# A change to a kernel

A Trainium2 kernel in raw Bass. Each change is traced through the code before it is run; then its result is given, and at the end why.

## The inputs

From the reference program:

~~~python
D_MODEL = 2048
BATCH = 1
SEQ = 512
DEPTH = 1
GRID_W = 64
CTX_LEN = 256
MLA_HEADS = 8
MLA_NOPE = 128
MLA_ROPE = 64
MLA_V = 128
Q_LORA = 512
KV_LORA = 256
ROPE_THETA = 10000.0
Q_BLOCK = 128
ML_HEADS = 4
ML_QK = 128
ML_V = 256
ML_INNER = ML_HEADS * ML_V
ML_CONV = 3
CHUNK = 64
N_GATES = 4 * ML_HEADS
D_FF = 5632
FFN_CONV = 3
MIX_WIDTH = MLA_HEADS * MLA_V + ML_INNER
OFF_CKV = Q_LORA
OFF_KR = Q_LORA + KV_LORA
OFF_U = OFF_KR + MLA_ROPE
OFF_V = OFF_U + ML_INNER
OFF_O = OFF_V + ML_INNER
OFF_G = OFF_O + ML_INNER
IN_COLS = OFF_G + N_GATES
ALPHA = (2.0 * DEPTH) ** 0.25
BETA = (8.0 * DEPTH) ** -0.25
EPS = 1e-6
N_MOD = 6
kernel_name = "hybrid_mla_mlstm_convffn_dit"
~~~

The reference program's inputs, by name, type and shape:

~~~text
x: float32 [1, 512, 2048]
c: float32 [1, 2048]
ctx: float32 [1, 256, 2048]
c_ctx: float32 [2048]
w_ada: float32 [1, 2048, 12288]
b_ada: float32 [1, 12288]
w_in: float32 [1, 2048, 3920]
g_q: float32 [1, 512]
w_uq: float32 [1, 512, 1536]
g_kv: float32 [1, 256]
w_ukv: float32 [1, 256, 2048]
ml_conv_w: float32 [1, 3, 1024]
ml_conv_b: float32 [1, 1024]
w_mq: float32 [1, 4, 256, 128]
w_mk: float32 [1, 4, 256, 128]
b_gate: float32 [1, 16]
g_hn: float32 [1, 4, 256]
w_out: float32 [1, 2048, 2048]
ln1_g: float32 [1, 2048]
ln1_b: float32 [1, 2048]
w_up: float32 [1, 2048, 11264]
ffn_conv_w: float32 [1, 3, 5632]
ffn_conv_b: float32 [1, 5632]
w_down: float32 [1, 5632, 2048]
ln2_g: float32 [1, 2048]
ln2_b: float32 [1, 2048]
~~~

## The kernel

This version passes the check below. Parts that the changes do not touch are left out, as marked.

~~~python
from contextlib import ExitStack
import numpy as np
import concourse.bass as bass
from concourse import mybir
F32 = mybir.dt.float32
F32R = mybir.dt.float32r
ALU = mybir.AluOpType
ACT = mybir.ActivationFunctionType
AX = mybir.AxisListType
P = 128
D = 2048
KT = D // P
LAT = 512
CTX = 256
TOK = CTX + LAT
GRID_W = 64
HEADS = 8
NOPE = 128
ROPE = 64
VD = 128
QD = NOPE + ROPE
Q_LORA = 512
KV_LORA = 256
QK = 4
KVK = 2
ML_HEADS = 4
# ... lines 27 to 39 left out
TB = TOK // P
LB = LAT // P
CB = CTX // P
ALPHA = 2.0 ** 0.25
EPS = 1e-6
ATT_SCALE = float(QD) ** -0.5
# ... lines 46 to 48 left out
V_GQ = 96
V_GKV = 100
# ... lines 51 to 58 left out
C_SWAP = 0
C_KDUP = 128
C_KSWAP = 256
C_COS = 384
C_SIN = C_COS + LAT
# ... lines 64 to 88 left out
    return c, np.eye(P, dtype=np.float32)
# ... lines 90 to 93 left out
        self.eng, self.sem, self.n = eng, sem, 0
    def at(self, value):
        self.n = value
    def after(self, ins):
        ins.then_inc(self.sem, 1)
        self.n = self.n + 1
        self.eng.wait_ge(self.sem, self.n)
# ... lines 101 to 112 left out
def load_and_modulate(nc, io, sb, sem, psum):
    ident, ones, vecs, cT, modT = sb["ident"], sb["ones"], sb["vecs"], sb["cT"], sb["modT"]
    ps = psum["all"]
# ... lines 116 to 125 left out
    w_in = [sem(f"a_w_in{s}") for s in range(4)]
    zeroed = sem("a_zeroed")
    silu_done = sem("a_silu_done")
    turned = sem("a_turned")
    turned_kept = sem("a_turned_kept")
# ... lines 131 to 139 left out
    def rows(ap):
        return ap.rearrange("(r p) -> r p", p=P)
    block = nc.Block()
    with block as block:
        @block.sync
        def _(sp):
# ... lines 146 to 163 left out
            for b in range(TB):
                src = io["ctx"][0, b * P:(b + 1) * P, :] if b < CB else io["x"][0, (b - CB) * P:(b - CB + 1) * P, :]
# ... lines 166 to 186 left out
        def _(dve):
            own = Chain(dve, dve_own)
# ... lines 189 to 196 left out
            for b in range(2):
                last = nc.vector.tensor_tensor(modT[:, :, b], mt[:, :, b], vecs[:, V_ADA:V_ADA + 32], ALU.add)
# ... lines 199 to 248 left out
def project_in(nc, io, sb, sem, psum):
    vecs, cT, ones = sb["vecs"], sb["cT"], sb["ones"]
    ps = psum["all"]
    hT_hi, hT_lo, zq, zkv, krg = sb["hT_hi"], sb["hT_lo"], sb["zq"], sb["zkv"], sb["krg"]
    scratch = io["scratch"]
    def at(name, shape, dtype, kb):
        return nc.alloc_sbuf_tensor_at(name, shape, dtype, offset=SB0 + int(kb * KB))
# ... lines 256 to 285 left out
    v_sent = sb["v_sent"]
# ... lines 287 to 302 left out
    def krg_parts():
        both = [(64, 64 + ROPE, kr_raw[:, :, :])]
        for d in range(2):
            for g in range(2):
                c0 = (2 * d + g) * ML_HEADS
# ... lines 308 to 312 left out
    with block as block:
        @block.sync
        def _(sp):
# ... lines 316 to 318 left out
            def fetch(n, col, half, it=0):
                s = (n - 2) % 4
                sp.dma_start(raw[:, s, :].rearrange("p (k m) -> p k m", m=P),
                             wv[:, 8 * half:8 * half + 8, bass.ds(col, P)]).then_inc(raw_in[s], 16)
# ... lines 323 to 345 left out
        def _(act):
# ... lines 347 to 401 left out
            for c in range(2):
                for s in range(8):
# ... lines 404 to 408 left out
                    elif (c, s) == (0, 3):
                        act.wait_ge(sum_ready, 1)
                        nc.scalar.activation(rms[:, 0:LAT], ps[:, 0, :], ACT.Sqrt, bias=sb["eps"][:],
                                             scale=1.0 / Q_LORA).then_inc(root_ready, 1)
                    elif (c, s) == (0, 4):
                        nc.scalar.activation(sq[:, 0:KVK, :], zkv[:], ACT.Square).then_inc(sq_ready, 1)
                    elif (c, s) == (0, 6):
                        act.wait_ge(sum_ready, 2)
                        nc.scalar.activation(rms[:, LAT:], ps[:, 0:2, :].rearrange("p a b -> p (a b)")[:, 0:TOK],
                                             ACT.Sqrt, bias=sb["eps"][:], scale=1.0 / KV_LORA).then_inc(root_ready, 1)
                act.wait_ge(half_done, V0 + 8 * c + 8)
                for t in range(TB):
                    e = (TB * c + t) % 4
                    if TB * c + t >= 4:
                        act.wait_ge(v_sent[e], 16 * ((TB * c + t) // 4))
                    nc.scalar.activation(v_out[:, e, :], ps[:, 2 + t, :], ACT.Copy).then_inc(v_ready, 1)
                    act.wait_ge(v_ready, 6 * c + t + 1)
                    act.dma_start(scratch["v"][t, :, 512 * c:512 * (c + 1)], v_out[:, e, :]).then_inc(v_sent[e], 16)
        @block.vector
        def _(dve):
            dve.wait_ge(hi_ready, 2)
            for a, b, src in krg_parts():
                last = nc.vector.tensor_tensor(w_lo_full[:, :, a:b], src, w_hi_full[:, :, a:b].bitcast(F32), ALU.subtract)
            last.then_inc(lo_ready, 2)
            lo_part(dve, Q0)
            own = Chain(dve, dve_own)
# ... lines 435 to 441 left out
            def convolve(i, e):
# ... lines 443 to 452 left out
                for src, dst, n in parts:
                    last = nc.vector.scalar_tensor_tensor(dst[:, 1:n], src[:, 0:n - 1], w(0), dst[:, 1:n],
                                                          ALU.mult, ALU.add)
                own.after(last)
                for src, dst, n in parts:
                    last = nc.vector.scalar_tensor_tensor(dst[:, 0:n - 1], src[:, 1:n], w(2), dst[:, 0:n - 1],
# ... lines 459 to 464 left out
            for n in range(V0, N - 1):
                lo_part(dve, n + 1)
                if n in (V0 + 4, V0 + 7):
                    r, z, nk, v, cols = [(0, zq, QK, V_GQ, slice(0, LAT)), (1, zkv, KVK, V_GKV, slice(LAT, LAT + TOK))][n == V0 + 7]
                    dve.wait_ge(root_ready, r + 1)
                    norm.after(nc.vector.reciprocal(rms[:, cols], rms[:, cols]))
                    for k in range(nk):
                        last = nc.vector.scalar_tensor_tensor(z[:, k, :], z[:, k, :], vecs[:, v + k:v + k + 1],
# ... lines 473 to 475 left out
        def _(pe):
            def chunk(n, it, lat, ctx, w_step=None):
                for half in range(2):
                    pe.wait_ge(lo_ready, 4 * it + n + half + 1)
                    for k in range(8):
                        kt = 8 * half + k
                        for p, (w, h) in enumerate([(w_hi, hT_hi), (w_hi, hT_lo), (w_lo, hT_hi)]):
                            first, last = kt == 0 and p == 0, kt == KT - 1 and p == 2
# ... lines 484 to 493 left out
            for e in range(2):
                pe.wait_ge(psum_kept, QK + e)
# ... lines 496 to 533 left out
ADA_COLS = 1024
def sum_ada(nc, io, sb, sem, pool, parts):
    cT = sb["cT"]
    tag = f"ada{parts[0]}"
    def at(name, shape, kb):
        return nc.alloc_sbuf_tensor_at(f"{tag}_{name}", shape, F32, offset=SB0 + int(kb * KB))
# ... lines 540 to 542 left out
    w_in = [sem(f"{tag}_w_in{s}") for s in range(4)]
# ... lines 544 to 546 left out
    own = Chain(pool, own_sem)
    def fetch(part, k):
        c0 = 2 * D + part * ADA_COLS
        pool.dma_start(w[:, k % 4, :], wv[:, k, c0:c0 + ADA_COLS] if isinstance(part, int) else
                       wv[:, k, bass.ds(c0, ADA_COLS)]).then_inc(w_in[k % 4], 16)
    with pool.Fori(0, len(parts)) as i:
        part = i + parts[0]
        own.at((2 * KT - 1) * i)
        for k in range(3):
            fetch(part, k)
        pool.wait_ge(sent, 16 * i)
        for k in range(KT):
            pool.wait_ge(w_in[k % 4], 64 * i + 16 * (k // 4 + 1))
            out = acc[:] if k == 0 else prod[:, k % 2, :]
            own.after(nc.gpsimd.tensor_tensor(out, w[:, k % 4, :], cT[:, k:k + 1].to_broadcast([P, ADA_COLS]), ALU.mult))
            if k + 3 < KT:
                fetch(part, k + 3)
            if k:
                own.after(nc.gpsimd.tensor_tensor(acc[:], acc[:], prod[:, k % 2, :], ALU.add))
        pool.dma_start(io["scratch"]["ada"][bass.ds(part, 1)].rearrange("a p m -> p a m"), acc[:]).then_inc(sent, 16)
    pool.wait_ge(sent, 16 * len(parts))
class GateRows:
    def __init__(self, nc):
        def at(name, shape, kb):
            return nc.alloc_sbuf_tensor_at(name, shape, F32, offset=SB0 + int(kb * KB))
        H = ML_HEADS
        self.arow = at("gr_arow", [H, 2, TOK], 38)
# ... lines 574 to 580 stand in the diff
        self.f = self.gate[:].rearrange("h (d g) t -> h g d t", g=2)[:, 1]
def gate_scans(nc, dve, own, rows, step, arow_ready, erow_ready):
    gate, soft, runs, arow, mrow, erow, init = rows.gate, rows.soft, rows.runs, rows.arow, rows.mrow, rows.erow, rows.init
    ctx, lat = slice(0, CTX), slice(CTX, TOK)
    def back(x):
        return x[:, ::-1]
    order = [(back, lambda x: x), (lambda x: x, back)]
    if step == 0:
        own.after(nc.vector.scalar_tensor_tensor(rows.f, rows.f, 0.0, soft[:], ALU.min, ALU.subtract))
        for d in range(2):
            for part, turn in zip((ctx, lat), order[d]):
                x = turn(gate[:, 2 * d + 1, part])
                last = nc.vector.tensor_tensor_scan(turn(runs[:, d, part]), x, x, 0.0, ALU.add, ALU.bypass)
        own.after(last)
    elif step == 1:
        for d in range(2):
            i_row = gate[:, 2 * d, :]
            nc.vector.tensor_tensor(arow[:, d, lat], i_row[:, lat], runs[:, d, lat], ALU.subtract)
            if d == 0:
                nc.vector.tensor_tensor(arow[:, d, 0:CTX - 1], i_row[:, 0:CTX - 1], runs[:, d, 1:CTX], ALU.add)
                last = nc.vector.tensor_copy(arow[:, d, CTX - 1:CTX], i_row[:, CTX - 1:CTX])
            else:
                nc.vector.tensor_tensor(arow[:, d, 1:CTX], i_row[:, 1:CTX], runs[:, d, 0:CTX - 1], ALU.add)
                last = nc.vector.tensor_copy(arow[:, d, 0:1], i_row[:, 0:1])
        last.then_inc(arow_ready, 1)
        dve.wait_ge(arow_ready, 1)
        own.after(nc.vector.tensor_reduce(init[:, :, 0:1], arow[:, :, ctx], AX.X, ALU.max))
        for d, t in [(0, 0), (1, CTX - 1)]:
            last = nc.vector.tensor_tensor(init[:, d, 1:2], init[:, d, 0:1], runs[:, d, t:t + 1], ALU.max)
        own.after(last)
    else:
        for d in range(2):
            turn = order[d][1]
            x = turn(arow[:, d, lat])
            last = nc.vector.tensor_tensor_scan(turn(mrow[:, d, :]), x, x, init[:, d, 1:2], ALU.max, ALU.max)
        own.after(last)
        own.after(nc.vector.tensor_tensor(erow[:], mrow[:], runs[:, :, lat], ALU.add))
        nc.vector.tensor_scalar(erow[:], erow[:], -1.0, EXP_MAX, ALU.mult, ALU.min)
        nc.vector.tensor_scalar(mrow[:], mrow[:], -1.0, None, ALU.mult).then_inc(erow_ready, 1)
def matrix_memory(nc, io, sb, sem, psum):
    vecs, ident = sb["vecs"], sb["ident"]
    ps = psum["all"]
    yT, rows = sb["yT"], sb["rows"]
    scratch = io["scratch"]
    def at(name, shape, kb):
        return nc.alloc_sbuf_tensor_at(name, shape, F32, offset=SB0 + int(kb * KB))
    H = ML_HEADS
    arow, mrow, erow = rows.arow, rows.mrow, rows.erow
    mask = at("d_mask", [P, 2, P], 21)
    negmb = at("d_negmb", [P, H, 2, LAT], 5)
    cols = at("d_cols", [P, 2, TB + LB, H], 207)
# ... lines 632 to 639 left out
    probT = at("d_probT", [P, 2, TB, LAT], 88)
# ... lines 641 to 662 left out
    prob_ready = sem("d_prob_ready")
# ... lines 664 to 674 left out
    modR, ones = sb["modR"], sb["ones"]
# ... lines 676 to 678 left out
    with block as block:
        @block.sync
        def _(sp):
# ... lines 682 to 696 left out
            for e in range(4):
                sp.wait_ge(sb["v_sent"][e], 16 * 2 * TB // 4)
# ... lines 699 to 711 left out
            sp.wait_ge(prob_ready, 2 * H)
# ... lines 713 to 715 left out
        def _(pool):
            sem.clear_last(pool)
            nc.gpsimd.memset(v1[:, :, :, ML_V:ML_V + 1], 1.0).then_inc(ones_ready, 1)
            sum_ada(nc, io, sb, sem, pool, range(7, 8))
        @block.scalar
        def _(act):
            def keep_spread(n):
                act.wait_ge(spread, n + 1)
                nc.scalar.activation(negmb[:, n // 2, n % 2, :], ps[:, 6 + n % 2, :], ACT.Copy).then_inc(spread_kept, 1)
            def keep_front(h):
# ... lines 726 to 728 left out
                nc.scalar.activation(kT[:, CTX:TOK], ps[:, 1, :], ACT.Copy).then_inc(qk_kept, 1)
                for b in range(TB):
                    act.wait_ge(s_done, TB * h + b + 1)
                    if b == 0 and h >= 2:
                        act.wait_ge(prob_ready, 2 * (h - 1))
                    nc.scalar.activation(sT[:, h % 2, b, :], ps[:, b % 4, :], ACT.Copy).then_inc(s_kept, 1)
# ... lines 735 to 742 left out
            def root(h):
                act.wait_ge(var_ready, h + 1)
                nc.scalar.activation(rstd[:, h % 2, :], mv[:, h % 2, :, 1], ACT.Sqrt, bias=sb["eps"][:]).then_inc(root_ready, 1)
# ... lines 746 to 759 left out
        def _(dve):
            own = Chain(dve, dve_own)
# ... lines 762 to 771 left out
            def weights(h, d):
# ... lines 773 to 777 left out
                for j in range(LB):
                    a, c = span(d, j)
                    last = nc.vector.tensor_tensor(probT[:, d, CB + j, a:c], decay[:, d, CB + j, a:c],
                                                   sT[:, h % 2, CB + j, a:c], ALU.mult)
                own.after(last)
                for j in range(LB):
                    x = probT[:, d, CB + j, j * P:(j + 1) * P]
                    last = nc.vector.tensor_tensor(x, x, mask[:, d, :], ALU.mult)
                last.then_inc(prob_ready, 1)
            def divide(h, d):
                if d == 0 and h >= 2:
                    dve.wait_ge(y_turned, 2 * (h - 1))
                for t in range(LB):
                    src = ps[:, 4 + t % 2, :]
# ... lines 792 to 798 left out
                    if d == 0:
                        nc.vector.tensor_scalar(out, src[:, 0:ML_V], inv, None, ALU.mult).then_inc(num_kept, 1)
                    else:
                        nc.vector.scalar_tensor_tensor(out, src[:, 0:ML_V], inv, out, ALU.mult, ALU.add).then_inc(num_kept, 1)
# ... lines 803 to 825 left out
            nc.vector.tensor_copy(cols[:].rearrange("p a b c -> p (a b c)"), ps[:, 5, 0:2 * (TB + LB) * H]).then_inc(cols_ready, 1)
# ... lines 827 to 848 left out
        def _(pe):
# ... lines 850 to 855 left out
            def front(h):
                pe.wait_ge(qk_in[h % 2], 48 * (h // 2 + 1))
                if h:
                    pe.wait_ge(s_kept, TB * h)
# ... lines 860 to 866 left out
                for b in range(TB):
                    if b >= 4:
                        pe.wait_ge(s_kept, TB * h + b - 3)
                    nc.tensor.matmul(ps[:, b % 4, :], kT[:, b * P:(b + 1) * P], qT[:], start=True,
                                     stop=True).then_inc(s_done, 1)
            def back(h):
                pe.wait_ge(v_in[h % 2], 16 * (h // 2 + 1))
                for d in range(2):
                    pe.wait_ge(prob_ready, 2 * h + d + 1)
# ... lines 876 to 884 left out
            def turn(h):
                pe.wait_ge(normed, h + 1)
                for e in range(2):
                    if h:
                        pe.wait_ge(y_kept, 2 * h + e - 1)
                    for t in range(LB):
                        mm = nc.tensor.transpose(ps[:, 6 + e, t * P:(t + 1) * P], hid[:, h % 2, t, e * P:(e + 1) * P], ident[:])
                    mm.then_inc(y_turned, 1)
            for d in range(2):
                for b in range(TB + LB):
                    src = arow[:, d, b * P:(b + 1) * P] if b < TB else erow[:, d, (b - TB) * P:(b - TB + 1) * P]
                    c0 = (d * (TB + LB) + b) * H
                    mm = nc.tensor.transpose(ps[:, 5, c0:c0 + H], src, ident[0:H, 0:H])
# ... lines 898 to 907 left out
            for h in range(1, H + 2):
# ... lines 909 to 912 left out
                if h >= 2:
                    turn(h - 2)
                if h == H:
                    pe.wait_ge(ada_in, 16)
                    for c in range(2 * KT):
                        mm = nc.tensor.matmul(ps[:, 3, c:c + 1], ada[:, c // 8, c % 8 * P:(c % 8 + 1) * P], ones[:, 0:1],
                                              start=True, stop=True)
                    mm.then_inc(ada_summed, 1)
class FirstLoadsC:
    def __init__(self, nc, stack):
        def at(name, shape, kb):
            return nc.alloc_sbuf_tensor_at(name, shape, F32, offset=SB0 + int(kb * KB))
        self.wq = [at(f"c_wq{s}", [P, QK, 2 * QD], kb) for s, kb in enumerate((150, 54))]
        self.wkv = [at(f"c_wkv{s}", [P, KVK, 4 * P], kb) for s, kb in enumerate((156, 60))]
        self.cst = at("c_cst", [P, C_MASKF], 173)
        self.cst_in = stack.enter_context(nc.semaphore("c_cst_in"))
        self.w_in = [stack.enter_context(nc.semaphore(f"c_w_in{s}")) for s in range(2)]
    def fetch(self, sp, io, pair, s):
        uq = io["w_uq"][0].rearrange("(k p) m -> p k m", p=P)
        ukv = io["w_ukv"][0].rearrange("(k p) m -> p k m", p=P)
        for e in range(2):
            c0 = pair * 2 * QD + e * QD
            sp.dma_start(self.wq[s][:, :, e * NOPE:(e + 1) * NOPE], uq[:, :, bass.ds(c0, NOPE)]).then_inc(self.w_in[s], 16)
            sp.dma_start(self.wq[s][:, :, 2 * NOPE + e * ROPE:2 * NOPE + (e + 1) * ROPE],
                         uq[:, :, bass.ds(c0 + NOPE, ROPE)]).then_inc(self.w_in[s], 16)
        sp.dma_start(self.wkv[s][:], ukv[:, :, bass.ds(pair * 4 * P, 4 * P)]).then_inc(self.w_in[s], 16)
    def fetch_first(self, sp, io):
# ... lines 940 to 968 stand in the diff
    exp_ready = sem("c_exp_ready")
# ... lines 970 to 977 stand in the diff
    soft_own = sem("c_soft_own")
    soft_ready = sem("c_soft_ready")
    arow_ready = sem("c_arow_ready")
    erow_ready = sem("c_erow_ready")
# ... lines 982 to 987 stand in the diff
    block = nc.Block()
    with block as block:
        @block.sync
        def _(sp):
            first_c.fetch(sp, io, 1, 1)
            H = ML_HEADS
            for d in range(2):
                for g in range(2):
                    r = 32 * g + H * d
# ... lines 997 to 1061 stand in the diff
            gates = Chain(dve, gate_own)
            dve.wait_ge(kr_turned, 1)
            dve.wait_ge(cst_in, 16)
            nc.vector.tensor_copy(kr2[:, 0:CTX], ps[:, 4, 0:CTX])
# ... lines 1066 to 1181 stand in the diff
        self.xs = nc.alloc_sbuf_tensor_at("e_xs", [P, 2, LB, P], F32, offset=SB0 + 118 * KB)
        self.raw_in = [stack.enter_context(nc.semaphore(f"f_raw_in{s}")) for s in range(3)]
        self.xs_in = [stack.enter_context(nc.semaphore(f"e_xs_in{s}")) for s in range(2)]
    def fetch_first(self, sp, io):
        out_w = io["w_out"][0].rearrange("(k p) m -> p k m", p=P)
        xv = io["x"][0].rearrange("(t p) m -> p t m", p=P)
        for n in range(2):
            cols = slice(n * P, (n + 1) * P)
            sp.dma_start(self.raw[:, n, :].rearrange("p (k m) -> p k m", m=P), out_w[:, :, cols]).then_inc(self.raw_in[n], 16)
            sp.dma_start(self.xs[:, n], xv[:, :, cols]).then_inc(self.xs_in[n], 16)
def finish(nc, io, sb, sem, psum):
    vecs, modR, ident, ones, eps = sb["vecs"], sb["modR"], sb["ident"], sb["ones"], sb["eps"]
    ps = psum["all"]
    yT, x1T, x1m_hi, x1m_lo = sb["yT"], sb["x1T"], sb["x1m_hi"], sb["x1m_lo"]
    def at(name, shape, dtype, kb):
        return nc.alloc_sbuf_tensor_at(name, shape, dtype, offset=SB0 + int(kb * KB))
    SLOT = KT * P
    first_e = sb["first_e"]
    raw, xs, raw_in, xs_in = first_e.raw, first_e.xs, first_e.raw_in, first_e.xs_in
    w_hi = at("f_w_hi", [P, 2, SLOT], F32R, 158)
    w_lo = at("f_w_lo", [P, 2, SLOT], F32R, 174)
    ada = at("e_ada", [P, 4, ADA_COLS], F32, 190)
    y_hi = at("e_y_hi", [P, KT, LAT], F32R, 54)
    y_lo = at("e_y_lo", [P, KT, LAT], F32R, 86)
    xa = at("e_xa", [P, 2, LAT], F32, 122)
    xp = at("e_xp", [P, 2, LAT], F32, 126)
    total = at("e_total", [P, LAT], F32, 130)
# ... lines 1209 to 1212 left out
    stat = at("e_stat", [P, 8, LB], F32, 207)
# ... lines 1214 to 1264 left out
    turned = sem("g_turned")
    turned_kept = sem("g_turned_kept")
# ... lines 1267 to 1289 left out
    GP, NBP, AG, NAB = range(4)
    block = nc.Block()
    with block as block:
        @block.gpsimd
        def _(pool):
            sem.clear_last(pool)
            def pivoted(m, s, it=0):
# ... lines 1297 to 1302 left out
                nc.gpsimd.tensor_tensor(sqtot[:], sqtot[:], sq[:, s, :], ALU.add).then_inc(sq_added, 1)
# ... lines 1304 to 1324 left out
        def _(sp):
# ... lines 1326 to 1329 left out
            def fetch(n, src, m, it=0, body=1):
                if not isinstance(it, int) or n >= 3:
                    sp.wait_ge(lo_ready, it * body + n - 2)
                sp.dma_start(raw[:, n % 3, :].rearrange("p (k m) -> p k m", m=m), src).then_inc(raw_in[n % 3], 16)
# ... lines 1334 to 1336 left out
            def fetch_xs(n, it=0):
                if not isinstance(it, int) or n >= 2:
                    sp.wait_ge(x_turned, it * 6 + n - 1)
                sp.dma_start(xs[:, n % 2], xv[:, :, bass.ds(it * 6 * P + n * P, P)]).then_inc(xs_in[n % 2], 16)
            def fetch_mlp(n, what, group, it=0):
                kind, j, half = what
# ... lines 1343 to 1364 left out
            for t in range(LB):
                for c, ready in enumerate((out_a_ready, out_b_ready)):
                    sp.wait_ge(ready, t + 1)
                    cols = slice(c * D // 2, (c + 1) * D // 2)
# ... lines 1369 to 1371 left out
        def _(act):
# ... lines 1373 to 1422 left out
            for m in range(KT):
                if m >= 2:
                    act.wait_ge(x1m_ready, m - 1)
                nc.scalar.activation(u[:, m % 2, :], ps[:, 7, :], ACT.Identity, bias=fold[:, NBP, m:m + 1],
                                     scale=fold[:, GP, m:m + 1]).then_inc(u_ready, 1)
# ... lines 1428 to 1430 left out
            def alpha_part(m):
                act.wait_ge(alpha_ready, m - 1) if m >= 2 else act.wait_ge(x1m_ready, KT)
                nc.scalar.activation(u[:, m % 2, :], ps[:, 7, :], ACT.Identity, bias=fold[:, NAB, m:m + 1],
                                     scale=fold[:, AG, m:m + 1]).then_inc(u2_ready, 1)
# ... lines 1435 to 1455 left out
            def keep_turned(q):
                act.wait_ge(turned, q + 1)
                for t in range(LB):
                    last = nc.scalar.activation(xnat[:, t, q * 512:(q + 1) * 512], ps[:, t, :], ACT.Copy)
                last.then_inc(turned_kept, 1)
# ... lines 1461 to 1470 left out
            for t in range(LB):
                nc.scalar.activation(xnat[:, t, :], xnat[:, t, :], ACT.Identity, bias=ginv[:, 1, t:t + 1],
                                     scale=ginv[:, 0, t:t + 1]).then_inc(normed, 1)
        @block.vector
        def _(dve):
            own = Chain(dve, dve_own)
# ... lines 1477 to 1492 left out
            scale = modR[:, 2 * KT:3 * KT]
# ... lines 1494 to 1637 left out
        def _(pe):
# ... lines 1639 to 1713 left out
            def turn(q):
                pe.wait_ge(down_kept, GROUPS * KT - KT + 4 * q + 4)
                if q:
                    pe.wait_ge(turned_kept, q)
                for t in range(LB):
                    for e in range(4):
                        mm = nc.tensor.transpose(ps[:, t, e * P:(e + 1) * P], x1T[:, 4 * q + e, t * P:(t + 1) * P], ident[:])
                mm.then_inc(turned, 1)
# ... lines 1722 to 1729 left out
def trunk_layer(nc, io, last_stage="g"):
    with ExitStack() as stack:
        def at(name, shape, dtype, kb):
            return nc.alloc_sbuf_tensor_at(name, shape, dtype, offset=SB0 + int(kb * KB))
        ps = stack.enter_context(nc.psum_tensor("ps", [P, 8, 512], F32))
        psum = {"all": ps}
        sb = {
# ... lines 1737 to 1756 left out
        sb["v_sent"] = [stack.enter_context(nc.semaphore(f"v_sent{s}")) for s in range(4)]
# ... lines 1758 to 1773 left out
def kernel(**inputs):
# ... lines 1775 to 1777 left out
    consts, ident = host_constants()
    arrays, io = {}, {}
    for name, a in [(n, inputs[n]) for n in IN_NAMES] + [("consts", consts), ("ident", ident)]:
        a = np.ascontiguousarray(a)
        arrays[f"in_{name}"] = a
        io[name] = nc.dram_tensor(f"in_{name}", a.shape, F32, kind="ExternalInput").ap()
    io["out"] = nc.dram_tensor("out", [1, LAT, D], F32, kind="ExternalOutput").ap()
# ... lines 1785 to 1787 left out
~~~

## The check

Each version is built for the chip and then run in the instruction-level simulator with its race detector on. The run must end, and the outputs must be finite and agree with the reference within bounds. A version can fail by a data race, a semaphore race, a deadlock, NaN or inf, wrong values, a read of memory that it has not written, or a refusal by the build. The simulator fills memory that was never written with NaN and refuses most reads of bytes that still belong to an earlier tile.

## Change 1, to the kernel above

~~~diff
--- before.py
+++ after.py
@@ -574,7 +574,7 @@
         self.mrow = at("gr_mrow", [H, 2, LAT], 44)
         self.erow = at("gr_erow", [H, 2, LAT], 48)
         self.gate = at("gr_gate", [H, 4, TOK], 136)
-        self.soft = at("gr_soft", [H, 2, TOK], 64)
+        self.soft = at("gr_soft", [H, 2, TOK], 30)
         self.runs = at("gr_runs", [H, 2, TOK], 73)
         self.init = at("gr_init", [H, 2, 2], 52)
         self.bias = at("gr_bias", [H, 4], 52.25)
@@ -940,29 +940,28 @@
         sp.dma_start(self.cst[:], io["consts"][:, 0:C_MASKF]).then_inc(self.cst_in, 16)
         self.fetch(sp, io, 0, 0)
 def attention(nc, io, sb, sem, psum):
-    vecs, ident, ones = sb["vecs"], sb["ident"], sb["ones"]
+    vecs, ident = sb["vecs"], sb["ident"]
     ps = psum["all"]
     zq, zkv, krg, yT, rows = sb["zq"], sb["zkv"], sb["krg"], sb["yT"], sb["rows"]
+    first_c = sb["first_c"]
+    wq, wkv, cst = first_c.wq, first_c.wkv, first_c.cst
     def at(name, shape, kb):
         return nc.alloc_sbuf_tensor_at(name, shape, F32, offset=SB0 + int(kb * KB))
-    first_c = sb["first_c"]
-    wq, wkv, cst = first_c.wq, first_c.wkv, first_c.cst
     kr2 = at("c_kr2", [P, TOK], 70)
-    qn = at("c_qn", [P, 2, LAT], 83)
-    qr = at("c_qr", [P, LAT], 87)
+    qn = [at(f"c_qn{s}", [P, 2, LAT], kb) for s, kb in enumerate((83, 64))]
+    qr = [at(f"c_qr{s}", [P, LAT], kb) for s, kb in enumerate((87, 68))]
     qr_raw = at("c_qr_raw", [P, LAT], 89)
     rot = at("c_rot", [P, LAT], 91)
-    kn = at("c_kn", [P, 2, TOK], 93)
-    vv = at("c_v", [P, TB, 2 * VD], 99)
+    kn = [at(f"c_kn{s}", [P, 2, TOK], kb) for s, kb in enumerate((93, 160))]
+    vv = [at(f"c_v{s}", [P, TB, 2 * VD], kb) for s, kb in enumerate((99, 166))]
     prob = at("c_prob", [P, 2, TOK], 106)
     probT = at("c_probT", [P, 2, TB, LAT], 112)
     stat = at("c_stat", [P, 4, 2 * LB * 2], 79.5)
     cst_in, w_in = first_c.cst_in, first_c.w_in
     kr_turned = sem("c_kr_turned")
     kr_ready = sem("c_kr_ready")
-    proj_done = sem("c_proj_done")
-    proj_kept = sem("c_proj_kept")
-    swap_done = sem("c_swap_done")
+    piece_done = sem("c_piece_done")
+    piece_kept = sem("c_piece_kept")
     qr_ready = sem("c_qr_ready")
     scores_done = sem("c_scores_done")
     negmax_ready = sem("c_negmax_ready")
@@ -970,8 +969,6 @@
     prob_ready = sem("c_prob_ready")
     turned = sem("c_turned")
     turned_kept = sem("c_turned_kept")
-    out_done = sem("c_out_done")
-    out_kept = sem("c_out_kept")
     dve_own = sem("c_dve_own")
     gate_in = sem("c_gate_in")
     biased = sem("c_biased")
@@ -982,6 +979,20 @@
     gate_own = sem("c_gate_own")
     PAIRS = HEADS // 2
     U = 2 * LB
+    PROJECT = [("q", 0), ("q", 1), ("q", 2), ("swap", 0), ("k", 0), ("k", 1), ("k", 2), ("k", 3), ("v", 0), ("v", 1), ("v", 2)]
+    BEHIND = {0: PROJECT[0:1], 2: PROJECT[1:2], 3: PROJECT[2:4], 4: PROJECT[4:6], 6: PROJECT[6:9], 7: PROJECT[9:11]}
+    def pieces(pair, u):
+        if u == 1:
+            return [("out", 1, pair - 1)] if pair else []
+        if u == 5:
+            return [("out", 0, pair)]
+        return [(kind, n, pair + 1) for kind, n in BEHIND[u]] if pair + 1 < PAIRS else []
+    PIECES = [(kind, n, 0) for kind, n in PROJECT] + [x for pair in range(PAIRS) for u in range(U) for x in pieces(pair, u)]
+    PIECES.append(("out", 1, PAIRS - 1))
+    def count(kind, n, pair):
+        return PIECES.index((kind, n, pair)) + 1
+    def bank(piece):
+        return 6 + PIECES.index(piece) % 2
     def scores(u):
         return ps[:, 2 * (u % 2):2 * (u % 2) + 2, :].rearrange("p a b -> p (a b)")[:, 0:TOK]
     turned_ps = ps[:, 4:6, :].rearrange("p a b -> p (a b)")[:, 0:TOK]
@@ -997,65 +1008,64 @@
                     sp.dma_start(rows.gate[:, 2 * d + g, :], krg[r:r + H, :]).then_inc(gate_in, 16)
             sp.dma_start(rows.bias[:], io["b_gate"][0].rearrange("(g h) -> h g", h=H),
                          allow_slow_non_contiguous=True).then_inc(gate_in, 16)
-            with sp.Fori(1, PAIRS // 2) as i:
-                for s in range(2):
-                    sp.wait_ge(proj_done, 10 * (2 * i + s))
-                    first_c.fetch(sp, io, 2 * i + s, s)
+            for pair in range(2, PAIRS):
+                sp.wait_ge(piece_done, count("v", 2, pair - 2))
+                first_c.fetch(sp, io, pair, pair % 2)
         @block.gpsimd
         def _(pool):
             sem.clear_last(pool)
             sum_ada(nc, io, sb, sem, pool, range(5, 7))
-        first = lambda pair: isinstance(pair, int)
-        def keep_turned(act, pair, u):
-            act.wait_ge(turned, U * pair + u + 1)
-            e, b = divmod(u, LB)
-            nc.scalar.activation(probT[:, e, :, b * P:(b + 1) * P], turned_ps.rearrange("p (a b) -> p a b", b=P),
-                                 ACT.Copy).then_inc(turned_kept, 1)
         @block.scalar
         def _(act):
             soft = Chain(act, soft_own)
-            def attend(pair):
-                for n in range(10):
-                    act.wait_ge(proj_done, 10 * pair + n + 1)
-                    bank = 6 + n % 2
-                    if n == 0:
-                        if not first(pair):
-                            act.wait_ge(qr_ready, 1 * pair)
-                        dst, src = qr_raw[:], ps[:, bank, :]
-                    elif n < 3:
-                        dst, src = qn[:, n - 1, :], ps[:, bank, :]
-                    elif n < 7:
-                        e, half = divmod(n - 3, 2)
-                        cols = slice(0, CTX) if half == 0 else slice(CTX, TOK)
-                        dst, src = kn[:, e, cols], ps[:, bank, 0:cols.stop - cols.start]
-                    else:
-                        t = 2 * (n - 7)
-                        dst, src = vv[:, t:t + 2, :], ps[:, bank, :].rearrange("p (a b) -> p a b", a=2)
-                    nc.scalar.activation(dst, src, ACT.Copy).then_inc(proj_kept, 1)
-                for u in range(U):
-                    act.wait_ge(negmax_ready, U * pair + u + 1)
-                    if u >= 2:
-                        act.wait_ge(turned, U * pair + u - 1)
-                    nc.scalar.activation(prob[:, u % 2, :], scores(u), ACT.Exp, bias=stat[:, 0, u:u + 1],
-                                         scale=ATT_SCALE, accum_out=stat[:, 1, u:u + 1]).then_inc(exp_ready, 1)
-                    if u >= 1:
-                        keep_turned(act, pair, u - 1)
-                    if first(pair) and u == 1:
-                        act.wait_ge(biased, 1)
-                        soft.after(nc.scalar.activation(rows.soft[:], rows.f, ACT.Abs))
-                        soft.after(nc.scalar.activation(rows.soft[:], rows.soft[:], ACT.Exp, scale=-1.0))
-                        nc.scalar.activation(rows.soft[:], rows.soft[:], ACT.Ln, bias=1.0).then_inc(soft_ready, 1)
-                    if first(pair) and u == U - 1:
-                        act.wait_ge(erow_ready, 1)
-                        nc.scalar.activation(rows.erow[:], rows.erow[:], ACT.Exp)
-                keep_turned(act, pair, U - 1)
-                for e in range(2):
-                    act.wait_ge(out_done, 2 * pair + e + 1)
-                    nc.scalar.activation(yT[:, bass.ds(2 * pair + e, 1), :], ps[:, 6 + e:7 + e, :],
-                                         ACT.Copy).then_inc(out_kept, 1)
-            attend(0)
-            with act.Fori(1, PAIRS) as pair:
-                attend(pair)
+            def keep(piece):
+                kind, n, pair = piece
+                act.wait_ge(piece_done, count(*piece))
+                src, s = ps[:, bank(piece), :], pair % 2
+                if kind == "q" and n == 0:
+                    if pair:
+                        act.wait_ge(qr_ready, pair)
+                    dst = qr_raw[:]
+                elif kind == "q":
+                    dst = qn[s][:, n - 1, :]
+                elif kind == "swap":
+                    dst = rot[:]
+                elif kind == "k":
+                    cols = slice(0, CTX) if n % 2 == 0 else slice(CTX, TOK)
+                    dst, src = kn[s][:, n // 2, cols], src[:, 0:cols.stop - cols.start]
+                elif kind == "v":
+                    dst, src = vv[s][:, 2 * n:2 * n + 2, :], src.rearrange("p (a b) -> p a b", a=2)
+                else:
+                    dst = yT[:, 2 * pair + n, :]
+                nc.scalar.activation(dst, src, ACT.Copy).then_inc(piece_kept, 1)
+            def keep_turned(v):
+                act.wait_ge(turned, v + 1)
+                e, b = divmod(v % U, LB)
+                nc.scalar.activation(probT[:, e, :, b * P:(b + 1) * P], turned_ps.rearrange("p (a b) -> p a b", b=P),
+                                     ACT.Copy).then_inc(turned_kept, 1)
+            for kind, n in PROJECT:
+                keep((kind, n, 0))
+            for v in range(PAIRS * U):
+                pair, u = divmod(v, U)
+                act.wait_ge(negmax_ready, v + 1)
+                if v >= 2:
+                    act.wait_ge(turned, v - 1)
+                nc.scalar.activation(prob[:, u % 2, :], scores(u), ACT.Exp, bias=stat[:, 0, u:u + 1],
+                                     scale=ATT_SCALE, accum_out=stat[:, 1, u:u + 1]).then_inc(exp_ready, 1)
+                for piece in pieces(pair, u):
+                    keep(piece)
+                if v:
+                    keep_turned(v - 1)
+                if v == 1:
+                    act.wait_ge(biased, 1)
+                    soft.after(nc.scalar.activation(rows.soft[:], rows.f, ACT.Abs))
+                    soft.after(nc.scalar.activation(rows.soft[:], rows.soft[:], ACT.Exp, scale=-1.0))
+                    nc.scalar.activation(rows.soft[:], rows.soft[:], ACT.Ln, bias=1.0).then_inc(soft_ready, 1)
+                if v == U - 1:
+                    act.wait_ge(erow_ready, 1)
+                    nc.scalar.activation(rows.erow[:], rows.erow[:], ACT.Exp)
+            keep_turned(PAIRS * U - 1)
+            keep(("out", 1, PAIRS - 1))
         @block.vector
         def _(dve):
             own = Chain(dve, dve_own)
@@ -1066,116 +1076,110 @@
             nc.vector.tensor_tensor(kr2[:, CTX:TOK], ps[:, 5, :], cst[:, C_COS:C_COS + LAT], ALU.mult)
             own.after(nc.vector.tensor_tensor(rot[:], ps[:, 3, :], cst[:, C_SIN:C_SIN + LAT], ALU.mult))
             nc.vector.tensor_tensor(kr2[:, CTX:TOK], kr2[:, CTX:TOK], rot[:], ALU.add).then_inc(kr_ready, 1)
-            base = own.n
+            def rotate(pair):
+                dve.wait_ge(piece_kept, count("swap", 0, pair))
+                if pair >= 2:
+                    dve.wait_ge(scores_done, U * (pair - 1))
+                nc.vector.tensor_tensor(rot[:], rot[:], cst[:, C_SIN:C_SIN + LAT], ALU.mult)
+                own.after(nc.vector.tensor_tensor(qr[pair % 2][:], qr_raw[:], cst[:, C_COS:C_COS + LAT], ALU.mult))
+                nc.vector.tensor_tensor(qr[pair % 2][:], qr[pair % 2][:], rot[:], ALU.add).then_inc(qr_ready, 1)
+            rotate(0)
             dve.wait_ge(gate_in, 80)
             for g in range(4):
                 last = nc.vector.tensor_scalar(rows.gate[:, g, :], rows.gate[:, g, :], rows.bias[:, g:g + 1], None, ALU.add)
             last.then_inc(biased, 1)
-            def attend(pair):
-                own.at(base + (1 + 2 * U) * pair)
-                dve.wait_ge(swap_done, pair + 1)
-                dve.wait_ge(proj_kept, 10 * pair + 10)
-                if not first(pair):
-                    dve.wait_ge(scores_done, U * pair)
-                nc.vector.tensor_tensor(rot[:], ps[:, 5, :], cst[:, C_SIN:C_SIN + LAT], ALU.mult)
-                own.after(nc.vector.tensor_tensor(qr[:], qr_raw[:], cst[:, C_COS:C_COS + LAT], ALU.mult))
-                nc.vector.tensor_tensor(qr[:], qr[:], rot[:], ALU.add).then_inc(qr_ready, 1)
-                for u in range(U):
-                    dve.wait_ge(scores_done, U * pair + u + 1)
-                    own.after(nc.vector.tensor_reduce(stat[:, 2, u:u + 1], scores(u), AX.X, ALU.max))
-                    nc.vector.tensor_scalar(stat[:, 0, u:u + 1], stat[:, 2, u:u + 1], -ATT_SCALE, None, ALU.mult)\
-                      .then_inc(negmax_ready, 1)
-                    dve.wait_ge(exp_ready, U * pair + u + 1)
-                    own.after(nc.vector.reciprocal(stat[:, 2, U + u:U + u + 1], stat[:, 1, u:u + 1]))
-                    nc.vector.tensor_scalar(prob[:, u % 2, :], prob[:, u % 2, :], stat[:, 2, U + u:U + u + 1], None,
-                                            ALU.mult).then_inc(prob_ready, 1)
-                    if first(pair) and 2 <= u < 5:
-                        if u == 2:
-                            dve.wait_ge(soft_ready, 1)
-                        gate_scans(nc, dve, gates, rows, u - 2, arow_ready, erow_ready)
-            attend(0)
-            with dve.Fori(1, PAIRS) as pair:
-                attend(pair)
+            for v in range(PAIRS * U):
+                pair, u = divmod(v, U)
+                dve.wait_ge(scores_done, v + 1)
+                own.after(nc.vector.tensor_reduce(stat[:, 2, u:u + 1], scores(u), AX.X, ALU.max))
+                nc.vector.tensor_scalar(stat[:, 0, u:u + 1], stat[:, 2, u:u + 1], -ATT_SCALE, None, ALU.mult)\
+                  .then_inc(negmax_ready, 1)
+                dve.wait_ge(exp_ready, v + 1)
+                own.after(nc.vector.reciprocal(stat[:, 2, U + u:U + u + 1], stat[:, 1, u:u + 1]))
+                nc.vector.tensor_scalar(prob[:, u % 2, :], prob[:, u % 2, :], stat[:, 2, U + u:U + u + 1], None,
+                                        ALU.mult).then_inc(prob_ready, 1)
+                if 2 <= v < 5:
+                    if v == 2:
+                        dve.wait_ge(soft_ready, 1)
+                    gate_scans(nc, dve, gates, rows, v - 2, arow_ready, erow_ready)
+                if u == 4 and pair + 1 < PAIRS:
+                    rotate(pair + 1)
         @block.tensor
         def _(pe):
+            def do_piece(piece):
+                kind, n, pair = piece
+                number = PIECES.index(piece)
+                if number >= 2:
+                    pe.wait_ge(piece_kept, number - 1)
+                out, s = ps[:, bank(piece), :], pair % 2
+                if kind == "q" and n == 0:
+                    pe.wait_ge(w_in[s], 80 * (pair // 2 + 1))
+                weights = wkv[s][:].rearrange("p k (e m) -> p k e m", m=2 * P)
+                if kind == "q":
+                    c0 = (2 * NOPE, 0, NOPE)[n]
+                    for k in range(QK):
+                        mm = nc.tensor.matmul(out, wq[s][:, k, c0:c0 + P], zq[:, k, :], start=(k == 0), stop=(k == QK - 1))
+                elif kind == "swap":
+                    pe.wait_ge(piece_kept, count("q", 0, pair))
+                    mm = nc.tensor.matmul(out, cst[:, C_SWAP:C_SWAP + P], qr_raw[:], start=True, stop=True)
+                elif kind == "k":
+                    a, b = (0, CTX) if n % 2 == 0 else (CTX, TOK)
+                    for k in range(KVK):
+                        mm = nc.tensor.matmul(out[:, 0:b - a], weights[:, k, n // 2, 0:NOPE], zkv[:, k, a:b],
+                                              start=(k == 0), stop=(k == KVK - 1))
+                elif kind == "v":
+                    for t in range(2):
+                        for k in range(KVK):
+                            mm = nc.tensor.matmul(out[:, t * 256:(t + 1) * 256], zkv[:, k, (2 * n + t) * P:(2 * n + t + 1) * P],
+                                                  weights[:, k, :, NOPE:2 * P], start=(k == 0), stop=(k == KVK - 1))
+                else:
+                    pe.wait_ge(turned_kept, U * pair + LB * (n + 1))
+                    pe.wait_ge(piece_kept, count("v", 2, pair))
+                    for t in range(TB):
+                        mm = nc.tensor.matmul(out, vv[s][:, t, n * VD:(n + 1) * VD], probT[:, n, t, :],
+                                              start=(t == 0), stop=(t == TB - 1))
+                mm.then_inc(piece_done, 1)
+            def score(v):
+                pair, u = divmod(v, U)
+                e, b = divmod(u, LB)
+                s = pair % 2
+                if u == 0:
+                    pe.wait_ge(piece_kept, count("k", 3, pair))
+                    pe.wait_ge(qr_ready, pair + 1)
+                if v >= 2:
+                    pe.wait_ge(exp_ready, v - 1)
+                r = slice(e * ROPE, (e + 1) * ROPE)
+                out = ps[:, 2 * (u % 2):2 * (u % 2) + 2, :]
+                for j, (a, c) in enumerate([(0, 512), (512, TOK)]):
+                    nc.tensor.matmul(out[:, j, 0:c - a], qn[s][:, e, b * P:(b + 1) * P], kn[s][:, e, a:c], start=True, stop=False)
+                    mm = nc.tensor.matmul(out[:, j, 0:c - a], qr[s][r, b * P:(b + 1) * P], kr2[r, a:c], start=False, stop=True)
+                mm.then_inc(scores_done, 1)
+            def turn(v):
+                pe.wait_ge(prob_ready, v + 1)
+                if v:
+                    pe.wait_ge(turned_kept, v)
+                for t in range(TB):
+                    mm = nc.tensor.transpose(ps[:, 4 + t // 4, (t % 4) * P:(t % 4 + 1) * P],
+                                             prob[:, v % 2, t * P:(t + 1) * P], ident[:])
+                mm.then_inc(turned, 1)
             pe.wait_ge(cst_in, 16)
             kr = krg[ROPE:P, :]
             nc.tensor.matmul(ps[:, 4, 0:CTX], cst[ROPE:P, C_KDUP:C_KDUP + P], kr[:, 0:CTX], start=True, stop=True)
             nc.tensor.matmul(ps[:, 5, :], cst[ROPE:P, C_KDUP:C_KDUP + P], kr[:, CTX:TOK], start=True, stop=True)
             nc.tensor.matmul(ps[:, 3, :], cst[ROPE:P, C_KSWAP:C_KSWAP + P], kr[:, CTX:TOK], start=True,
                              stop=True).then_inc(kr_turned, 1)
-            with pe.Fori(0, PAIRS // 2) as i:
-                for s in range(2):
-                    pair = 2 * i + s
-                    pe.wait_ge(w_in[s], 80 * i + 80)
-                    pe.wait_ge(out_kept, 2 * pair)
-                    n = 0
-                    wkvs = wkv[s][:].rearrange("p k (e m) -> p k e m", m=2 * P)
-                    def bank_free(n):
-                        if n >= 2:
-                            pe.wait_ge(proj_kept, 10 * pair + n - 1)
-                    for c0 in (2 * NOPE, 0, NOPE):
-                        bank_free(n)
-                        for k in range(QK):
-                            mm = nc.tensor.matmul(ps[:, 6 + n % 2, :], wq[s][:, k, c0:c0 + P], zq[:, k, :], start=(k == 0), stop=(k == QK - 1))
-                        mm.then_inc(proj_done, 1)
-                        n += 1
-                    pe.wait_ge(proj_kept, 10 * pair + 1)
-                    pe.wait_ge(kr_ready, 1)
-                    nc.tensor.matmul(ps[:, 5, :], cst[:, C_SWAP:C_SWAP + P], qr_raw[:], start=True, stop=True)\
-                      .then_inc(swap_done, 1)
-                    for e in range(2):
-                        for a, b in [(0, CTX), (CTX, TOK)]:
-                            bank_free(n)
-                            for k in range(KVK):
-                                mm = nc.tensor.matmul(ps[:, 6 + n % 2, 0:b - a], wkvs[:, k, e, 0:NOPE], zkv[:, k, a:b],
-                                                      start=(k == 0), stop=(k == KVK - 1))
-                            mm.then_inc(proj_done, 1)
-                            n += 1
-                    for t in range(0, TB, 2):
-                        bank_free(n)
-                        for tt in range(2):
-                            for k in range(KVK):
-                                mm = nc.tensor.matmul(ps[:, 6 + n % 2, tt * 256:(tt + 1) * 256],
-                                                      zkv[:, k, (t + tt) * P:(t + tt + 1) * P], wkvs[:, k, :, NOPE:2 * P],
-                                                      start=(k == 0), stop=(k == KVK - 1))
-                        mm.then_inc(proj_done, 1)
-                        n += 1
-                    def score(u):
-                        e, b = divmod(u, LB)
-                        if u < 2:
-                            pe.wait_ge(prob_ready, U * pair)
-                        else:
-                            pe.wait_ge(exp_ready, U * pair + u - 1)
-                        r = slice(e * ROPE, (e + 1) * ROPE)
-                        out = ps[:, 2 * (u % 2):2 * (u % 2) + 2, :]
-                        for j, (a, c) in enumerate([(0, 512), (512, TOK)]):
-                            nc.tensor.matmul(out[:, j, 0:c - a], qn[:, e, b * P:(b + 1) * P], kn[:, e, a:c], start=True, stop=False)
-                            mm = nc.tensor.matmul(out[:, j, 0:c - a], qr[r, b * P:(b + 1) * P], kr2[r, a:c], start=False, stop=True)
-                        mm.then_inc(scores_done, 1)
-                    def turn(u):
-                        pe.wait_ge(prob_ready, U * pair + u + 1)
-                        pe.wait_ge(turned_kept, U * pair + u)
-                        for t in range(TB):
-                            mm = nc.tensor.transpose(ps[:, 4 + t // 4, (t % 4) * P:(t % 4 + 1) * P],
-                                                     prob[:, u % 2, t * P:(t + 1) * P], ident[:])
-                        mm.then_inc(turned, 1)
-                    def weigh(e):
-                        pe.wait_ge(turned_kept, U * pair + LB * (e + 1))
-                        for t in range(TB):
-                            mm = nc.tensor.matmul(ps[:, 6 + e, :], vv[:, t, e * VD:(e + 1) * VD], probT[:, e, t, :],
-                                                  start=(t == 0), stop=(t == TB - 1))
-                        mm.then_inc(out_done, 1)
-                    pe.wait_ge(proj_kept, 10 * pair + 10)
-                    pe.wait_ge(qr_ready, pair + 1)
-                    for u in range(U + 1):
-                        if u < U:
-                            score(u)
-                        if u >= 1:
-                            turn(u - 1)
-                        if u == LB + 2:
-                            weigh(0)
-                    weigh(1)
+            for kind, n in PROJECT:
+                do_piece((kind, n, 0))
+            pe.wait_ge(kr_ready, 1)
+            for v in range(PAIRS * U):
+                pair, u = divmod(v, U)
+                score(v)
+                for piece in pieces(pair, u):
+                    do_piece(piece)
+                if v:
+                    turn(v - 1)
+            turn(PAIRS * U - 1)
+            do_piece(("out", 1, PAIRS - 1))
 class FirstLoadsE:
     def __init__(self, nc, stack):
         self.raw = nc.alloc_sbuf_tensor_at("f_raw", [P, 3, KT * P], F32, offset=SB0 + 134 * KB)
~~~

### Trace

1. The diff, hunk by hunk.
   - `gr_soft` moves from 64 to 30.
   - `qn`, `qr`, `kn` and `vv` become pairs of slots (83/64, 87/68, 93/160, 99/166). `ones` goes.
   - `proj_*`, `swap_done` and `out_*` become `piece_done`/`piece_kept`.
   - `PROJECT`, `BEHIND`, `PIECES`, `count` and `bank` (PSUM banks 6 and 7) are new.
   - SP's fetch loop is unrolled and waits on `piece_done`.
   - ACT gets `keep`, `keep_turned` and a flat loop over 32 values of `v`. The swap result now goes to `rot`.
   - DVE gets `rotate(pair)`, which reads `rot` in SBUF instead of PSUM bank 5.
   - PE gets `do_piece`, `score` and `turn`. `pe.wait_ge(kr_ready, 1)` moves behind the pair-0 pieces.

2. Space. `qn[1]` is 2*512*4 = 4 KiB at 64..68, `qr[1]` 2 KiB at 68..70, and `kr2` starts at 70. `kn[1]` is 2*768*4 = 6 KiB at 160..166 and `vv[1]` 6*256*4 = 6 KiB at 166..172, with `cst` at 173. `wq[0]` and `wkv[0]` fill 150..160; `wq[1]` and `wkv[1]` fill 54..64. These printed buffers do not overlap. `soft` takes 30..36, below `arow` at 38. The places of `yT`, `v_out` and the buffers of `sum_ada` are in left-out lines, so overlaps with them stay undecided.

3. Piece list. Pair 0 gives 11 pieces, indices 0 to 10. Next come q0 of pair 1 (u=0), q1 (u=2), q2 and swap (u=3), k0 and k1 (u=4), out 0 (u=5), k2, k3 and v0 (u=6), v1 and v2 (u=7). Out 1 of pair 0 comes at v=9. `BEHIND` has no key 1 or 5, but `pieces` returns before it is indexed with either. Total: 44 + 8 = 52. PE and ACT walk the same order.

4. Banks 6 and 7. Piece `number` waits `piece_kept >= number - 1`, so piece `number - 2`, the last user of the same bank, has been copied. Piece 2 waits for 1 and piece 51 for 50. The bank reuse is ordered.

5. Can the flat loop deadlock? PE runs score(v), pieces(v), turn(v-1). ACT's exp(v) waits `turned >= v - 1`, which is turn(v-2), issued before score(v). score(v) waits exp(v-2). turn(v-1) waits `prob_ready >= v`, from DVE trip v-1, and `turned_kept >= v - 1`, from ACT trip v-1. Out 0 at u=5 needs `turned_kept >= 8*pair + 4`, reached at the end of ACT trip u=4. Out 1 at v=9 needs 8, reached at the end of trip 8. No cycle. At the last trip, v=31, turn(30) follows, then turn(31) and the final out piece with 32 kept.

6. Gate work. ACT at v=1 waits `biased`, which DVE increments before its loop. At v=7 it waits `erow_ready`, which comes from DVE's v=4. Both are reachable.

7. Slot reuse. `qn[0]`, `kn[0]` and `vv[0]` are rewritten for pair 2 during pair 1, from v=10 on. ACT has then seen `negmax_ready >= 11`, which follows scores of pair 1 and so PE's in-order pair-0 scores. Out 1 of pair 0 was kept at v=9, and `vv[0]` is written from v=14. `qr[0]` is rewritten after `scores_done >= 8`. Weights for pair 2 wait `piece_done >= 11`, the last read of pair 0. All of these are covered.

8. `rot` now has two writers on different engines. Who touches it, and in which order? At its start DVE does `own.after(nc.vector.tensor_tensor(rot[:], ps[:, 3, :], ...))`, then reads `rot` in `nc.vector.tensor_tensor(kr2[:, CTX:TOK], kr2[:, CTX:TOK], rot[:], ALU.add).then_inc(kr_ready, 1)`. ACT writes `rot[:]` in `keep(("swap", 0, 0))`. For later pairs, `keep(("q", 0, pair))` waits `qr_ready >= pair`, which follows the preceding rotate's reads. For pair 0 `if pair:` skips that wait.

9. The only wait of the pair-0 swap copy is `act.wait_ge(piece_done, count("swap", 0, 0))`, value 4. Could that imply DVE's progress through PE? PE waits `cst_in`, issues the three kr matmuls, then q0 after `w_in[0] >= 80`, q1, q2 after `piece_kept >= 1`, and swap after `piece_kept >= 2` and `>= 1`. None of these is incremented by DVE. ACT's earlier keeps wait on `piece_done` 1, 2 and 3, again from PE alone.

10. Before the change `pe.wait_ge(kr_ready, 1)` stood in front of the swap matmul, and its result was read by DVE itself, so `rot` had a single engine. Now that wait comes after `for kind, n in PROJECT: do_piece((kind, n, 0))`. It protects banks 3, 4 and 5 for the scores and turns, but the swap piece has already been issued and may already be in `rot`.

11. In the other direction, DVE does not wait on ACT before its kr work: it waits `kr_turned` and `cst_in`. `rotate(0)` waits `piece_kept >= 4` only afterwards. So ACT's write of all 512 columns of `rot` is unordered both with DVE's write of the same bytes and with its read in the `kr2` add. The Trainium architecture page says that engines run in parallel and meet only through semaphores; none links this pair.

12. How likely is a real overlap? PE has twelve K-tile matmuls of 512 columns plus the swap before ACT's write, while DVE has a few short operations. The usual timing probably leaves DVE first and the values right. That is timing, not an order. With the race detector on, two conflicting accesses by different engines without a semaphore path are a fault.

13. Remaining places. On PE `kr2` is first read by score(0), behind `kr_ready`. DVE reads banks 3, 4 and 5 before that signal, and pair-0 pieces use only 6 and 7. The swap matmul reads `qr_raw` after `piece_kept >= 1`. Pair 1's rewrite of `qr_raw` waits `qr_ready >= 1`, which follows both the swap matmul and DVE's read. No further fault in the printed lines.

14. Weighing. The loop protocol holds and no deadlock appears. The `rot` conflict for pair 0 exists on every schedule, since no chain of waits joins ACT's copy to DVE's kr rotation. It is met at the start of attention. Wrong values would need an unlucky timing and come second. The forecast is a data race on `rot`.

Verdict before the run: it fails with a data race (chance of passing: 6 in 100).

### Result

The version failed with a data race.

~~~text
RaceCondition: Single-core race (core 0)
WRITE(c_rot_3384) without proper synchronization with prior op READ(c_rot_3384) which is DVE instruction #180, but this WRITE is only synchronized with DVE instructions through #176.
Prior Instruction I-3987 : DVE TensorTensor wait:S[c_dve_own]>=1 out=[dt.float32@c_kr2_3378_set+256:[[768, 128], [1, 512]]] in=[dt.float32@c_kr2_3378_set+256:[[768, 128], [1, 512]], dt.float32@c_rot_3384_set:[[512, 128], [1, 512]]] op=AluOpType.add  update:S[c_kr_ready]++1
Current Instruction I-3713 : ACT Activation wait:S[c_piece_done]>=4 out=[dt.float32@c_rot_3384_set:[[512, 128], [1, 512]]] in=[dt.float32@ps_set+3584:[[4096, 128], [1, 512]], 0, 1, 0] func=ActivationFunctionType.Copy  update:S[c_piece_kept]++1
~~~

## Trying a fix

Steps 8 to 11 found it: DVE #180, I-3987, is the `kr2` add that reads `rot`, and I-3713 is ACT's pair-0 swap copy, whose `c_piece_done` >= 4 covers DVE only through #176. The copy itself needs `kr_ready`.

~~~diff
--- before.py
+++ after.py
@@ -1030,4 +1030,6 @@
                     dst = qn[s][:, n - 1, :]
                 elif kind == "swap":
+                    if pair == 0:
+                        act.wait_ge(kr_ready, 1)
                     dst = rot[:]
                 elif kind == "k":
~~~

The `kr2` add increments `kr_ready` after its read of `rot`, so the pair-0 copy now follows both DVE accesses. No cycle arises: DVE reaches that add on `kr_turned`, `cst_in` and its own `dve_own` alone, before any wait on ACT. Later copies already follow `qr_ready` through the q0 copy. The remaining risk is a second fault that the early stop hid, mainly an overlap of the new addresses with buffers in left-out lines. Chance of passing: 88 in 100.

The patched version failed with a data race.

~~~text
RaceCondition: Single-core race (core 0)
WRITE(c_kn1_3386) without proper synchronization with prior op READ(b_v_out_577) that updates v_sent0 to 48, but this WRITE only waited on v_sent0 >= 32. The prior op is SDMA packets on HWDGE queue of Activation (qActDynamicHW) engines 0,1,2,3,4,5,6,7,8,9,10,11,12,13,14,15 (#24 on engine 0).
Prior Instruction I-1451 : ACT DMACopy wait:S[b_v_ready]>=9 out=[dt.float32@scratch_v_set+262656:[[1024, 128], [1, 512]]] in=[dt.float32@b_v_out_577_set:[[2048, 128], [1, 512]]] queue=qActDynamicHW mode=Copy oob_is_err=True cce_op=AluOpType.bypass single_packet=False ant_dge_precooked=True  update:S[v_sent0]+=16
Current Instruction I-3766 : ACT Activation wait:S[c_piece_done]>=17 out=[dt.float32@c_kn1_3386_set+256:[[1536, 128], [1, 512]]] in=[dt.float32@ps_set+3072:[[4096, 128], [1, 512]], 0, 1, 0] func=ActivationFunctionType.Copy  update:S[c_piece_kept]++1
~~~

### A second try, on top of the first

The first fault is gone: the run now stops on another one that it hid. I-3766 is ACT's copy of piece k1 of pair 1 (piece 17), writing 161..163 KiB in `kn[1]`. I-1451 is `project_in`'s DMA out of `v_out` with `v_ready` >= 9, so c = 1, t = 2, e = 0: the third on slot 0, bringing `v_sent0` to 48. ACT waited only for 32, before refilling that slot. The change set this off by placing `kn[1]` at 160. The only printed wait for 48 is SP's, in `matrix_memory`. Four 2 KiB slots follow each other, so later ones likely lie under the rest of `kn[1]` and under `vv[1]`. ACT must see all four counts at 48 before pair 1's k0; its later copies follow in order.

~~~diff
--- before.py
+++ after.py
@@ -1034,4 +1034,7 @@
                     dst = rot[:]
                 elif kind == "k":
+                    if pair == 1 and n == 0:
+                        for e in range(4):
+                            act.wait_ge(sb["v_sent"][e], 16 * 2 * TB // 4)
                     cols = slice(0, CTX) if n % 2 == 0 else slice(CTX, TOK)
                     dst, src = kn[s][:, n // 2, cols], src[:, 0:cols.stop - cols.start]
~~~

Twelve DMAs over four slots give three each, 48 per semaphore, and 16 * 2 * 6 // 4 is 48, the count SP already awaits later. All were issued before attention, so the wait ends and cannot close a cycle. It covers ACT's writes to both `kn[1]` and `vv[1]`. What remains is mainly an overlap of the rest of `kn[1]`, of `vv[1]` or of `qr[1]` with another buffer in left-out lines, not yet reached by the failed run. Chance of passing: 85 in 100.

The patched version passed the check.

The run confirms the two waits together; the patched version was not run on a chip. The patch cures both faults, keeps the whole change and gives up only freedom of order on ACT. A 2 KiB slot 0 that meets 161..163 starts above 159 and below 163, so the four slots reach into `vv[1]`. The second try says that the counts must be seen before pair 1's k0, which is one copy too strict: the failed run reported nothing for k0's copy to 160..161, so a wait on them is needed only from k1 on. No run tested the other three `v_sent` waits alone.

## Why change 1 failed

The rule for `rot` is in the Trainium architecture page: engines run in parallel and are ordered only by semaphores. In the original kernel DVE alone touched `rot`: it read the swap from bank 5 itself, and PE waited for `kr_ready` before filling that bank.

The second fault follows a rule for DMAs: the full count of a DMA's completion semaphore shows an engine that the DMA is done with its source, since of that semaphore's values only the full count means that all data has landed, as the Trainium skill's page "DMA: Bandwidth & Descriptors" explains. That the issuing engine has moved on, or that a smaller count was seen for an earlier DMA of the slot, is not enough. Before the change `kn` lay at 93..99 and `vv` at 99..105, so neither was placed on these bytes.

A chip is exposed to the `rot` conflict too, because an ACT copy that lands between DVE's write of `rot` and the `kr2` add would spoil `kr2`, and one that lands before that write would be overwritten; not run.

The trace in hindsight. The forecast was right about the first failure. Steps 8 to 10 decided it. The recounts hold: swap is the fourth piece, 44 + 8 gives 52, out 1 of pair 0 falls at v=9 and needs 8 kept, and the last piece needs 24 + 8 = 32. Step 12's likely timing is a guess and was marked so. Step 2 left the places of `yT`, `v_out` and the `sum_ada` buffers open because their lines are left out. The second message settles `v_out`: it shares bytes with `kn[1]`. Step 7 checked reuse of the slots at index 0, but not what earlier work the new slots at index 1 displace. Step 14 named one fault; the first stop hid the other, which rests on the left-out place of `v_out`.

To carry over. When a copy into a scratch buffer moves to another engine, trace the waits of its first trip back to every earlier user of that buffer, including one-off setup work before the loop. A wait moved later on a third engine may have carried that order. When a buffer gets a new address, do the same for the earlier users of those bytes, and count DMAs of earlier stages that may still read or write them.
